# A change to a kernel

A Trainium2 kernel in Tile for eight cores. Each change is traced through the code before it is run; then its result is given, and at the end why.

## The inputs

From the reference program:

~~~python
D_MODEL = 1024
BATCH = 1
SEQ = 512
DEPTH = 2
GRID_W = 64
CTX_LEN = 256
N_MIXERS = 2
NORM_EPS = 1e-6
ATTN_HEADS = 16
ATTN_KV_HEADS = 4
HEAD_DIM = D_MODEL // ATTN_HEADS
ATTN_GROUP = ATTN_HEADS // ATTN_KV_HEADS
Q_WIDTH = ATTN_HEADS * HEAD_DIM
KV_WIDTH = ATTN_KV_HEADS * HEAD_DIM
QKV_WIDTH = Q_WIDTH + 2 * KV_WIDTH
AXIS_DIM = HEAD_DIM // 2
ROPE_THETA = 10000.0
Q_BLOCK = 128
HGRN_WIDTH = D_MODEL
HGRN_EXPAND = 128
HGRN_HEADS = HGRN_WIDTH // HGRN_EXPAND
HGRN_DK = HGRN_EXPAND
HGRN_DV = HGRN_WIDTH // HGRN_HEADS
HGRN_CHUNK = 64
FFN_HIDDEN = ((8 * D_MODEL // 3 + 255) // 256) * 256
N_ATTN_LAYERS = (DEPTH + 1) // 2
N_HGRN_LAYERS = DEPTH // 2
kernel_name = 'hybrid_gqa_hgrn2_adaln_prefix_dit'
_drawn_inputs = setup_float32
def setup_float32(seed: int = 0) -> dict:
    key = jax.random.key(0)
    ks = jax.random.split(key, 19)
    D = D_MODEL
    def nrm(k, shape, scale):
        return jax.random.normal(k, shape, jnp.float32) * scale
    return {
        'x': nrm(ks[0], (BATCH, SEQ, D), 1.0),
        'c': nrm(ks[1], (BATCH, D), 1.0),
        'ctx': nrm(ks[2], (BATCH, CTX_LEN, D), 1.0),
        'c_ctx': nrm(ks[3], (D,), 1.0),
        'ada_w': nrm(ks[4], (DEPTH, D, 6 * D), 0.5 * D ** -0.5),
        'ada_b': nrm(ks[5], (DEPTH, 6 * D), 0.02),
        'norm_mix_w': 1.0 + nrm(ks[6], (DEPTH, D), 0.05),
        'norm_ffn_w': 1.0 + nrm(ks[7], (DEPTH, D), 0.05),
        'attn_w_qkv': nrm(ks[8], (N_ATTN_LAYERS, D, QKV_WIDTH), D ** -0.5),
        'attn_q_norm': 1.0 + nrm(ks[9], (N_ATTN_LAYERS, HEAD_DIM), 0.05),
        'attn_k_norm': 1.0 + nrm(ks[10], (N_ATTN_LAYERS, HEAD_DIM), 0.05),
        'attn_w_o': nrm(ks[11], (N_ATTN_LAYERS, Q_WIDTH, D), Q_WIDTH ** -0.5),
        'hgrn_w_in': nrm(ks[12], (N_HGRN_LAYERS, D, 5 * HGRN_WIDTH), D ** -0.5),
        'hgrn_lb_logits': nrm(ks[13], (DEPTH, HGRN_WIDTH), 0.5),
        'hgrn_out_norm': 1.0 + nrm(ks[14], (N_HGRN_LAYERS, HGRN_WIDTH), 0.05),
        'hgrn_w_o': nrm(ks[15], (N_HGRN_LAYERS, HGRN_WIDTH, D), HGRN_WIDTH ** -0.5),
        'ffn_w_in': nrm(ks[16], (DEPTH, D, 2 * FFN_HIDDEN), D ** -0.5),
        'ffn_w_out': nrm(ks[17], (DEPTH, FFN_HIDDEN, D), FFN_HIDDEN ** -0.5),
        'final_norm_w': 1.0 + nrm(ks[18], (D,), 0.05),
    }
def setup_float32(seed=0):
    import zlib
    import numpy as np
    out = dict(_drawn_inputs(seed))
    spreads = {}
    factors = {'ctx': 3.822,
     'norm_mix_w': 3.68,
     'attn_q_norm': 8.0,
     'attn_k_norm': 8.0,
     'hgrn_out_norm': 7.002,
     'norm_ffn_w': 3.188}
    for name, (base, spread) in spreads.items():
        noise = np.random.default_rng([zlib.crc32(name.encode()), seed]).standard_normal(out[name].shape)
        drawn = base * np.exp(spread * noise) if base else spread * noise
        out[name] = __import__('jax').numpy.asarray(drawn.astype(out[name].dtype))
    for name, factor in factors.items():
        out[name] = (out[name] * factor).astype(out[name].dtype)
    return out
def setup_inputs():
    return {k: jnp.asarray(v).astype(jnp.bfloat16) for k, v in setup_float32(0).items()}
~~~

## The kernel

This version passes the check below. Parts that the changes do not touch are left out, as marked.

~~~python
import ml_dtypes
import numpy as np
import concourse.bass as bass
from concourse import mybir
BF = mybir.dt.bfloat16
F32 = mybir.dt.float32
FR = mybir.dt.float32r
U16 = mybir.dt.uint16
AF = mybir.ActivationFunctionType
OP = mybir.AluOpType
AX = mybir.AxisListType
G8 = [list(range(8))]
S8 = ("core_a", "core_b", "hbm")
EPS = 1e-6
# ... lines 15 to 25 left out
def _rope_tables():
    n, gw, ad = 512, 64, 32
# ... lines 28 to 35 left out
def kernel(tc, ins, outs):
    nc = tc.nc
    V, A, P, T, S = nc.vector, nc.scalar, nc.gpsimd, nc.tensor, nc.sync
# ... lines 39 to 50 left out
    with es:
        W = es.enter_context(tc.sbuf_pool(name="w", bufs=1))
        K = es.enter_context(tc.sbuf_pool(name="k", bufs=1))
        X = es.enter_context(tc.sbuf_pool(name="x", bufs=2))
        PS = es.enter_context(tc.psum_pool(name="ps", bufs=4))
        PB = es.enter_context(tc.psum_pool(name="pb", bufs=2))
        def wt(shape, dt=BF, name=None, tag=None):
            return W.tile(shape, dt, name=name, tag=tag or name)
        def psb(name="mm"):
            return PS.tile([128, 512], F32, tag="mm", name=name)
# ... lines 61 to 64 left out
        h2_all, h3_all, fin_all, r1, o1_all = h1_all, h1_all, h1_all, r0, o0_all
        every = mod_all + o0_all + h1_all + r0
        order = contextlib.ExitStack()
# ... lines 68 to 71 left out
        def gather(dst, src):
            sem = next(sem_iter)
            n = cc.remote_dma_broadcast_einops(dst[:], src, remote_sem=sem, repeat="R p f -> S p R f")
            cc.wait_inc(sem, n, acquire=[dst[:]])
        def alltoall(dst, src):
            sem = next(sem_iter)
            n = cc.remote_dma_broadcast_einops(dst[:], src, remote_sem=sem, rearrange="R p S f -> S p R f")
            cc.wait_inc(sem, n, acquire=[dst[:]])
# ... lines 80 to 85 left out
        A.dma_start(out=vrow1[0:8, :], in_=ins["c"][0, :].rearrange("(c p) -> c p", p=128))
        A.dma_start(out=vrow1[8:16, :], in_=ins["c_ctx"][:].rearrange("(c p) -> c p", p=128))
        identb = wt([128, 128], BF, "identb")
# ... lines 89 to 97 left out
        A.dma_start(out=vrow[32:44, :], in_=ins["ada_b"][:, :].rearrange("l (c p) -> (l c) p", p=128))
        P.dma_start(out=vrow[0:16, :], in_=ins["norm_mix_w"][:, :].rearrange("l (c p) -> (l c) p", p=128))
        P.dma_start(out=vrow[16:32, :], in_=ins["norm_ffn_w"][:, :].rearrange("l (c p) -> (l c) p", p=128))
        A.dma_start(out=vrow[44:52, :], in_=ins["hgrn_out_norm"][0, :].rearrange("(c p) -> c p", p=128))
        P.dma_start(out=vrow[52:60, :], in_=ins["final_norm_w"][:].rearrange("(c p) -> c p", p=128))
        P.dma_start(out=vrow[60:62, :], in_=ins["hgrn_lb_logits"][:, :])
# ... lines 104 to 106 left out
        def load_x(i):
            t = X.tile([128, D], BF, tag="t2k", bufs=7, name=f"x{i}")
            if i >= 2:
                V.tensor_copy(t[0:1, 0:1], mine0[0][0:1, 0, 0:1])
            src = ins["ctx"][0, i * 128:(i + 1) * 128, :] if i < 2 else ins["x"][0, (i - 2) * 128:(i - 1) * 128, :]
# ... lines 112 to 125 left out
        const = wt([128, 512], F32, "const")
# ... lines 127 to 130 left out
        P.dma_start(out=qkw[:, 0, :], in_=ins["attn_q_norm"][0:1, :].partition_broadcast(128))
        P.dma_start(out=qkw[:, 1, :], in_=ins["attn_k_norm"][0:1, :].partition_broadcast(128))
        identr = wt([128, 128], FR, "identr")
        wz = wt([128, 512], BF, "wz")
        V.memset(wz[:], 0.0)
        def warm(n):
            ps = psb("ps_warm")
            for _ in range(n):
                T.matmul(ps[:], identb[:], wz[:], start=True, stop=True)
        wo0 = wt([128, 8, 128], BF, "wo0")
        hwi = wt([128, 8, 5, 128], BF, "hwi")
        wo1 = wt([128, 8, 128], BF, "wo1")
        fwi = [wt([128, 8, 2, 352], BF, "fwi0")]
        fwo = [wt([128, 3, D], BF, f"fwo{l}") for l in range(2)]
        masks = wt([128, 2, 512], U16, "masks")
        def hold(tile_ap, src_ap):
            P.tensor_copy(tile_ap, src_ap)
        def load_ffn(l):
            for au in range(2):
                S.dma_start(
                    out=fwi[l][:, :, au, :],
                    in_=ins["ffn_w_in"][l, :, bass.ds(pid * 352 + au * 2816, 352)].rearrange("(c p) n -> p c n", p=128),
                )
            S.dma_start(out=fwo[l][:, 0:2, :], in_=ins["ffn_w_out"][l, 0:256, :].rearrange("(c p) n -> p c n", p=128))
            S.dma_start(out=fwo[l][0:96, 2, :], in_=ins["ffn_w_out"][l, 256:352, :])
# ... lines 156 to 168 left out
        onesb = wt([128, 128], BF, "onesb")
        P.memset(onesb[:], 1.0)
        mhalf = wt([128, 8], F32, "mhalf")
# ... lines 172 to 184 left out
        sc = wt([128, 8, 2, 2], BF, "silu_c")
# ... lines 186 to 199 left out
        def mod_stage(l):
# ... lines 201 to 206 left out
            psv = ps[:, 0:24].rearrange("p (j x l) -> p j x l", x=2, l=2)
# ... lines 208 to 277 left out
        ps = psb("ps_b4")
# ... lines 279 to 288 left out
        bbc = wt([128, 2, 256], F32, "bbc")
        A.copy(bbc[:].rearrange("p n c -> p (n c)"), psb_[:])
# ... lines 291 to 293 left out
        qT = wt([128, 768], FR, "qT")
        kT = wt([128, 768], FR, "kT")
        vv = wt([128, 6, 64], BF, "vv")
        def qkv_mm(p):
            ps = psb("ps_qkv")
            n = 1 if p == 0 else 0
            for i in range(2):
                for k in range(8):
                    t0 = (2 * p + i) * 128
                    T.matmul(ps[:, i * 256:(i + 1) * 256], xT[:, k, t0:t0 + 128], wr[n][:, k, :], start=k == 0, stop=k == 7)
            return ps
        def qkv_a(p, ps):
            n = 1 if p == 0 else 0
            r = X.tile([128, 2, 256], F32, tag="t2k", bufs=7, name="qkv")
            for i in range(2):
                V.scalar_tensor_tensor(r[:, i, :], ps[:, i * 256:(i + 1) * 256], rsx[:, 2 * p + i:2 * p + i + 1], bbc[:, n, :], OP.mult, OP.add)
            sq = X.tile([128, 2, 192], BF, tag="junk", bufs=1, name="qsq")
            ss = X.tile([128, 6], F32, tag="qss", name="qss")
            for i in range(2):
                for h in range(3):
                    A.activation(sq[:, i, 64 * h:64 * h + 64], r[:, i, 64 * h:64 * h + 64], AF.Square, accum_out=ss[:, 3 * i + h:3 * i + h + 1])
            t1 = X.tile([128, 2, 192], F32, tag="t2k", bufs=7, name="qt1")
            tl = slice(2 * p, 2 * p + 2)
            V.tensor_tensor(t1[:, :, 0:128].rearrange("p i (h d) -> p i h d", h=2), r[:, :, 0:128].rearrange("p i (h d) -> p i h d", h=2),
                            cw[:, tl, 0, :].unsqueeze(2).to_broadcast([128, 2, 2, 64]), OP.mult)
            V.tensor_tensor(t1[:, :, 128:192], r[:, :, 128:192], cw[:, tl, 1, :], OP.mult)
            if p:
                t2 = X.tile([128, 2, 192], F32, tag="t2k", bufs=7, name="qt2")
                for i in range(2):
                    for h, hn_, eng in ((0, 2, V if i else P), (2, 1, V)):
                        ov = t2[:, i, 64 * h:64 * (h + hn_)].rearrange("p (h a b c) -> p h a b c", h=hn_, a=2, b=2)
                        iv = r[:, i, 64 * h:64 * (h + hn_)].rearrange("p (h a b c) -> p h a b c", h=hn_, a=2, b=2)
                        for b in range(2):
                            sv = sw[:, 2 * p + i, 1 if h == 2 else 0, :].rearrange("p (a b c) -> p a b c", a=2, b=2)[:, :, b, :]
                            eng.tensor_tensor(ov[:, :, :, b, :], iv[:, :, :, 1 - b, :], sv.unsqueeze(1).to_broadcast([128, hn_, 2, 16]), OP.mult)
            rsq(ss[:], ss[:], 64)
            P.tensor_copy(vv[:, 2 * p:2 * p + 2, :], r[:, :, 192:256])
            if p:
                V.tensor_tensor(t1[:], t1[:], t2[:], OP.add)
            return t1, ss
        def qkv_b(p, t1, ss):
            qk = X.tile([128, 2, 4, 64], FR, tag="t2k", bufs=7, name="qk")
            V.tensor_tensor(qk[:, 0, 0:3, :], t1[:, 0, :].rearrange("p (h d) -> p h d", h=3),
                            ss[:, 0:3].unsqueeze(2).to_broadcast([128, 3, 64]), OP.mult)
            V.tensor_tensor(qk[:, 1, 0:3, :], t1[:, 1, :].rearrange("p (h d) -> p h d", h=3),
                            ss[:, 3:6].unsqueeze(2).to_broadcast([128, 3, 64]), OP.mult)
            for i in range(2):
                A.activation(qk[:, i, 3, :], t1[:, i, 128:192], AF.Copy, scale=ss[:, 3 * i + 2:3 * i + 3])
            pq = PS.tile([128, 2, 2, 128], FR, tag="mm", name="ps_qkT")
            for i in range(2):
                T.transpose(pq[:, 0, i, :], qk[:, i, 0:2, :].rearrange("p h d -> p (h d)"), identr[:])
                T.transpose(pq[:, 1, i, :], qk[:, i, 2:4, :].rearrange("p h d -> p (h d)"), identr[:])
            A.copy(qT[:, 256 * p:256 * p + 256], pq[:, 0].rearrange("p i n -> p (i n)").bitcast(F32))
            A.copy(kT[:, 256 * p:256 * p + 256], pq[:, 1].rearrange("p i n -> p (i n)").bitcast(F32))
        def attn_scores(i, h):
            ns = 2 if i < 2 else 6
            sl = slice(64 * h, 64 * h + 64)
            sc_ = PB.tile([128, 1024], F32, tag="sc", name="ps_sc")
            n = ns * 128
            for lo in range(0, n, 512):
                hi = min(n, lo + 512)
                T.matmul(sc_[:, lo:hi], qT[sl, i * 128:(i + 1) * 128], kT[sl, lo:hi], start=True, stop=True)
            st = X.tile([128, 4], F32, tag="ast", bufs=4, name="ast")
            V.tensor_reduce(st[:, 1:2], sc_[:, 0:n], AX.X, OP.max, negate=True)
            pr = X.tile([128, 768], BF, tag="t2k", bufs=7, name="prob")
            A.activation(pr[:, 0:n], sc_[:, 0:n], AF.Exp, bias=st[:, 1:2], accum_out=st[:, 2:3])
            return st, pr
        attn_o = {}
        def attn_tr(i, h, st, pr):
# ... lines 363 to 365 left out
            for j in range(ns):
                T.transpose(pT[:, j * 128:(j + 1) * 128], pr[:, j * 128:(j + 1) * 128], identb[:])
            pb = X.tile([128, 768], BF, tag="t2k", bufs=7, name="probT")
            (A.copy if h else V.tensor_copy)(pb[:, 0:n], pT[:, 0:n])
            V.reciprocal(st[:, 3:4], st[:, 2:3])
            return i, h, st, pb
        def attn_pv(i, h, st, pb):
            ns = 2 if i < 2 else 6
            if h == 0:
                attn_o[i] = X.tile([128, 128], BF, tag="o_tm", name="o_tm")
                if i % 2 == 0:
                    attn_o["pay", i // 2] = X.tile([128, 256], BF, tag="opay", name="opay")
            o, pay = attn_o[i], attn_o["pay", i // 2]
            po = psb("ps_o")
            for j in range(ns):
                T.matmul(po[:, 0:64], pb[:, j * 128:(j + 1) * 128], vv[:, j, :], start=j == 0, stop=j == ns - 1)
            V.tensor_scalar(o[:, 64 * h:64 * h + 64], po[:, 0:64], st[:, 3:4], None, OP.mult)
        def attn_oT(i, h):
            if h == 1:
                o, pay = attn_o[i], attn_o["pay", i // 2]
                pT2 = PS.tile([128, 128], BF, tag="mm", name="ps_oT")
                T.transpose(pT2[:], o[:], identb[:])
                A.copy(pay[:, (i % 2) * 128:(i % 2) * 128 + 128], pT2[:])
                if i % 2:
                    gather(o0_all[i // 2], pay[:])
        def payload_a(h, s):
            pay = X.tile([128, 260], BF, tag="pay", name="pay")
            sq = X.tile([128, 256], BF, tag="psq", name="psq")
            A.activation(sq[:], h, AF.Square)
            V.tensor_scalar(pay[:, 0:256], h, s, None, OP.mult)
            return pay, sq
        def payload_b(pay, sq, dst):
            ps = psb("ps_ss")
            for i in range(2):
                T.matmul(ps[:, i:i + 1], sq[:, i * 128:(i + 1) * 128], onesb[:, 0:1], start=True, stop=True)
            V.tensor_copy(pay[:, 256:258], ps[:, 0:2])
            V.tensor_tensor(pay[:, 258:260], ps[:, 0:2], pay[:, 256:258], OP.subtract)
            gather(dst, pay[:])
        def proj_residual(src, wo, h, gate, n):
            ps = psb("ps_y")
            for k in range(8):
                T.matmul(ps[:, 0:n], wo[:, k, :], src(k), start=k == 0, stop=k == 7)
            V.scalar_tensor_tensor(h, ps[:, 0:n], gate, h, OP.mult, OP.add)
        def rstd_tok(hall):
            ss = X.tile([128, 2], F32, tag="rss", name="rss")
            V.tensor_reduce(ss[:], hall[:, :, 256:260].rearrange("p r (x i) -> p i r x", i=2), AX.XY, OP.add)
            rt = X.tile([128, 2], FR, tag="rst", bufs=6, name="rst")
            rsq(rt[:], ss[:], D)
            return rt
        def rstd_bcast(rt):
            ps = psb("ps_rb")
            for i in range(2):
                T.matmul(ps[:, i * 128:(i + 1) * 128], rt[:, i:i + 1].to_broadcast([128, 128]), identr[:], start=True, stop=True)
            rb = X.tile([128, 256], F32, tag="rb", name="rb")
            A.copy(rb[:], ps[:, 0:256])
            return rb
        HT = ((0, 128), (1, 128), (2, 96))
        def ffn_bias(l):
            shb = wt([128, 8, 2], BF, f"shb2_{l}")
            V.tensor_copy(shb[:], mods[l]["sh2"])
            ps = psb("ps_fb")
            for ht, m in HT:
                for au in range(2):
                    o = (ht * 2 + au) * 2
                    for k in range(8):
                        T.matmul(ps[0:m, o:o + 2], fwi[l][:, k, au, ht * 128:ht * 128 + m], shb[:, k, :], start=k == 0, stop=k == 7)
            fb = wt([128, 3, 2, 2], F32, f"fb{l}")
            V.tensor_copy(fb[:, 0:2].rearrange("p t a n -> p (t a n)"), ps[:, 0:8])
            V.tensor_copy(fb[0:96, 2].rearrange("p a n -> p (a n)"), ps[0:96, 8:12])
            fbh = wt([128, 3, 2], F32, f"fbh{l}")
            V.tensor_scalar(fbh[:, 0:2], fb[:, 0:2, 0, :], 0.5, None, OP.mult)
            V.tensor_scalar(fbh[0:96, 2], fb[0:96, 2, 0, :], 0.5, None, OP.mult)
            return fb, fbh
        class Ffn:
            def __init__(self, l, hall, fbs, n, dst):
                self.l, self.hall, self.fbs, self.n, self.dst = l, hall, fbs, n, dst
                self.ps, self.au, self.tt, self.ab = {}, {}, {}, {}
                self.actt = self.sendt = None
            def rs(self):
                self.rt = rstd_tok(self.hall)
            def rb(self):
                self.rbt = rstd_bcast(self.rt)
            def mm(self, ht, aus=(0, 1)):
                m = HT[ht][1]
                if 0 in aus:
                    self.ps[ht] = psb("ps_ff")
                for au in aus:
                    for k in range(8):
                        T.matmul(self.ps[ht][0:m, au * 256:(au + 1) * 256], fwi[self.l][:, k, au, ht * 128:ht * 128 + m],
                                 self.hall[:, k, 0:256], start=k == 0, stop=k == 7)
            def post_a(self, ht):
# ... lines 457 to 459 left out
                au_ = X.tile([128, 2, 256], F32, tag="t2k", bufs=7, name="au")
                V.tensor_tensor(au_[0:m], self.ps[ht][0:m, :].rearrange("p (a t) -> p a t", a=2),
                                self.rbt[0:m, :].unsqueeze(1).to_broadcast([m, 2, 256]), OP.mult)
                ab = X.tile([128, 256], BF, tag="silu", bufs=4, name="ab")
                tt = X.tile([128, 256], BF, tag="silu", bufs=4, name="tt")
                A.activation(tt[0:m, :], au_[0:m, 0, :], AF.Tanh, scale=0.5, bias=fbh[0:m, ht, n:n + 1])
                A.activation(ab[0:m, :], au_[0:m, 0, :], AF.Identity, bias=fb[0:m, ht, 0, n:n + 1])
                self.au[ht], self.tt[ht], self.ab[ht] = au_, tt, ab
            def post_b(self, ht):
                m = HT[ht][1]
                tt, ab, au_ = self.tt[ht], self.ab[ht], self.au[ht]
                if self.actt is None:
                    self.actt = X.tile([128, 3, 256], BF, tag="act", name="act")
                V.scalar_tensor_tensor(tt[0:m, :], tt[0:m, :], 1.0, ab[0:m, :], OP.add, OP.mult)
                V.scalar_tensor_tensor(self.actt[0:m, ht, :], au_[0:m, 1, :], self.fbs[0][0:m, ht, 1, self.n:self.n + 1], tt[0:m, :], OP.add, OP.mult)
            def out(self, c):
                if self.sendt is None:
                    self.sendt = X.tile([128, 8, 256], BF, tag="send", name="send")
                ps = psb("ps_fo")
                for d in range(2):
                    for ht, m in HT:
                        T.matmul(ps[:, d * 256:(d + 1) * 256], fwo[self.l][0:m, ht, (2 * c + d) * 128:(2 * c + d + 1) * 128],
                                 self.actt[0:m, ht, :], start=ht == 0, stop=ht == 2)
                (A.copy if c % 2 else V.tensor_copy)(self.sendt[:, 2 * c:2 * c + 2, :].rearrange("p c n -> p (c n)"), ps[:])
                if c == 3:
                    alltoall(self.dst, self.sendt[:])
        def ffn_sum(r, h, gate):
            ps = psb("ps_rs")
            for k in range(8):
                T.matmul(ps[:, 0:256], identb[:], r[:, k, :], start=k == 0, stop=k == 7)
            V.scalar_tensor_tensor(h, ps[:, 0:256], gate, h, OP.mult, OP.add)
# ... lines 491 to 495 left out
        def gl(p):
            return 1 if p == 0 else 0
        stash = {}
        def wo_a0(p):
            proj_residual(lambda k: o0_all[p][:, k, :], wo0, hp(p), g1[0][:, gl(p):gl(p) + 1], 256)
            stash["w", p] = payload_a(hp(p), s2o[0][:, gl(p):gl(p) + 1])
        def wo_b0(p):
            payload_b(*stash["w", p], h1_all[p])
        def sum_a0(p):
            ffn_sum(r0[p], hp(p), g2[0][:, gl(p):gl(p) + 1])
            stash["s", p] = payload_a(hp(p), s1o[:, gl(p):gl(p) + 1])
        def sum_b0(p):
            payload_b(*stash["s", p], h2_all[p])
# ... lines 509 to 514 left out
        pss.append(qkv_mm(2))
        sum_x(4)
        qa.append(qkv_a(1, pss[1]))
# ... lines 518 to 520 left out
        fb0 = ffn_bias(0)
        qa.append(qkv_a(2, pss[2]))
# ... lines 523 to 526 left out
        hold(adaw[1][0:1, 0, 0:1], vv[0:1, 0, 0:1])
        load_group2()
        P.tensor_copy(hT[:], xT[:, bass.ds(ppid, 1), :].rearrange("p o t -> p (o t)").bitcast(F32))
        F = [Ffn(0, h1_all[p], fb0, gl(p), r0[p]) for p in range(3)]
# ... lines 531 to 533 left out
        def mod1():
            mod_use(1)
            g1.append(own_gate(1, 16, "g1_1"))
            g2.append(own_gate(1, 40, "g2_1", 0.5))
            s2o.append(own(mods[1]["s2"], "s2o_1"))
            return own(mods[1]["s1"], "s1o_1")
        for step in range(nu + 3):
# ... lines 541 to 558 left out
            if step == 12:
                F[0].mm(0, (1,))
                F[0].rb()
                s1o = mod1()
                m1 = mods[1]
            if step == 13:
                wo_a0(1)
                F[0].mm(1)
                F[0].post_a(0)
            if step == 14:
                wo_b0(1)
        fno = wt([128, 1], F32, "fno")
        V.tensor_copy(fno[:], fnorm[:, bass.ds(vpid, 1)])
        F[0].mm(2)
        F[0].post_a(1)
        F[0].post_b(0)
        F[0].post_a(2)
        F[0].post_b(1)
        F[0].post_b(2)
        F[1].rs()
        F[1].mm(0)
        F[0].out(0)
        F[0].out(1)
        wo_a0(2)
        F[0].out(2)
        F[0].out(3)
        wo_b0(2)
        ap2 = wt([128, 24, 512], BF, "arest_pads", tag="big2")
        arest = [ap2[:, 6 * d:6 * d + 6] for d in range(2)]
        pad12 = ap2[:, 12:24]
        adiag = [wt([128, 512], BF, f"adiag{d}", tag="qT" if d == 0 else "kT") for d in range(2)]
# ... lines 590 to 597 stand in the diff
        F[1].post_a(1)
        F[1].post_b(0)
        F[1].post_a(2)
        F[1].post_b(1)
        F[1].post_b(2)
        F[2].rs()
        F[2].mm(0)
        F[1].out(0)
        sum_a0(0)
        F[1].out(1)
        F[1].out(2)
        sum_b0(0)
        F[1].out(3)
        F[2].rb()
        F[2].mm(1)
        F[2].post_a(0)
        F[2].mm(2)
        F[2].post_a(1)
        F[2].post_b(0)
# ... lines 617 to 624 stand in the diff
        V.tensor_copy(shb1[:], m1["sh1"])
        hbr = wt([2, 640], FR, "hbr", tag="big0")
        ps = psb("ps_hb")
        for k in range(8):
            T.matmul(ps[0:2, :], shb1[:, k, :], hwi[:, k, 0:4, :].rearrange("p j n -> p (j n)"), start=k == 0, stop=k == 7)
        A.copy(hbr[:, 0:512], ps[0:2, :])
        ps = psb("ps_vb")
        for k in range(8):
            T.matmul(ps[0:2, 0:128], shb1[:, k, :], hwi[:, k, 4, :], start=k == 0, stop=k == 7)
        A.copy(hbr[:, 512:640], ps[0:2, 0:128])
        hb = wt([128, 4, 2], F32, "hb")
        hbh = wt([128, 4, 2], F32, "hbh")
        bv = wt([128, 2, 128], F32, "bv")
        F[2].out(0)
        sum_a0(1)
        F[2].out(1)
        F[2].out(2)
        sum_b0(1)
        F[2].out(3)
        ps = psb("ps_hbT")
        for j in range(4):
            T.matmul(ps[:, 2 * j:2 * j + 2], hbr[:, j * 128:(j + 1) * 128], identr[0:2, 0:2], start=True, stop=True)
        for n in range(2):
            T.matmul(ps[:, 128 + n * 128:256 + n * 128], identr[0:2, n:n + 1].to_broadcast([2, 128]), hbr[:, 512:640], start=True, stop=True)
        V.tensor_copy(hb[:].rearrange("p j n -> p (j n)"), ps[:, 0:8])
        V.tensor_scalar(hbh[:].rearrange("p j n -> p (j n)"), ps[:, 0:8], 0.5, None, OP.mult)
        V.tensor_copy(bv[:].rearrange("p n c -> p (n c)"), ps[:, 128:384])
        lb = wt([128, 5], F32, "lb")
        V.tensor_tensor(lb[:, 0:1], lbl[:, 0:1], lbl[:, 1:2], OP.subtract)
        V.tensor_scalar(lb[:, 0:1], lb[:, 0:1], 80.0, None, OP.min)
        A.activation(lb[:, 0:1], lb[:, 0:1], AF.Exp)
        V.tensor_scalar(lb[:, 0:1], lb[:, 0:1], 1.0, None, OP.add)
        V.reciprocal(lb[:, 1:2], lb[:, 0:1])
        V.tensor_scalar(lb[:, 2:3], lb[:, 1:2], -1.0, 1.0, OP.mult, OP.add)
        V.tensor_scalar(lb[:, 2:3], lb[:, 2:3], 0.5, None, OP.mult)
        V.tensor_scalar(lb[:, 3:4], lb[:, 1:2], LB_FLOOR, lb[:, 2:3], OP.max, OP.add)
        V.tensor_scalar(lb[:, 4:5], lb[:, 2:3], -1.0, None, OP.mult)
        oml, lbf, noml = lb[:, 2:3], lb[:, 3:4], lb[:, 4:5]
        sgw = wt([128, 4, 768], F32, "sgw", tag="big0")
        sg = [sgw[:, d] for d in range(2)]
        gw = [sgw[:, 2 + d] for d in range(2)]
        kk = [wt([128, 768], BF, f"kk{d}") for d in range(2)]
# ... lines 667 to 848 stand in the diff
            proj_residual(lambda k: o1_all[p][:, k, :], wo1, hp(p + 1), g1[1][:, 0:1], 256)
            pays.append(payload_a(hp(p + 1), s2o[1][:, 0:1]))
            if p:
                warm(2)
            payload_b(*pays[p], h3_all[p])
        dump("hmid1", hT[:])
        def sum_a1(p):
            ffn_sum(r1[p], hp(p + 1), g2[1][:, 0:1])
            stash["t", p] = payload_a(hp(p + 1), fno[:, 0:1])
        def sum_b1(p):
            payload_b(*stash["t", p], fin_all[p])
        warm(8)
        for g in G:
            g.rs()
            g.mm(0)
            if g is G[1]:
                for c in range(4):
                    G[0].out(c)
            g.rb()
            g.mm(1)
            g.post_a(0)
            g.mm(2)
            g.post_a(1)
            g.post_b(0)
            g.post_a(2)
            g.post_b(1)
            g.post_b(2)
        warm(2)
# ... lines 877 to 883 left out
        for p in range(2):
            if p:
                sum_a1(1)
                warm(2)
                sum_b1(1)
                warm(6)
            rt = rstd_tok(fin_all[p])
            for i in range(2):
                ps = PS.tile([128, 8, 128], BF, tag="mm", name="ps_fT")
                for c in range(8):
                    T.transpose(ps[:, c, :], fin_all[p][:, c, i * 128:(i + 1) * 128], identb[:])
                ot = X.tile([128, D], BF, tag="t2k", bufs=7, name="ot")
                if i:
                    A.activation(ot[:], ps[:].rearrange("p c n -> p (c n)"), AF.Copy, scale=rt[:, i:i + 1].bitcast(F32))
                else:
                    V.tensor_scalar(ot[:], ps[:].rearrange("p c n -> p (c n)"), rt[:, i:i + 1].bitcast(F32), None, OP.mult)
                t0 = 256 * p + 128 * i
                S.dma_start(out=out[0, t0:t0 + 128, :], in_=ot[:])
        order.close()
~~~

## The check

Each version is built for the chip and then run in the instruction-level simulator with its race detector on. The run must end, and the outputs must be finite and agree with the reference within bounds. A version can fail by a data race, a semaphore race, a deadlock, NaN or inf, wrong values, a read of memory that it has not written, or a refusal by the build. The simulator fills memory that was never written with NaN and refuses most reads of bytes that still belong to an earlier tile. Tile gives a tile its slot at its first write; tiles of one tag take their slots in the order in which the code first writes them, while other ready work may be reordered; a deadlock over slots is found when the kernel is built. The race detector takes semaphore waits and drains, with what follows from them, as order. Queue order serves between TensorE's matmuls and transposes, except in the row-tile case below; on another engine it does not order a compute instruction's write after an earlier compute instruction's read, whatever the distance. It also counts as data races, when nothing orders them, two engines on one PSUM bank and 32-partition quadrant, reads included; two matmuls from different row tiles of one tiling mode into one bank and quadrant; and two Pool instructions in which different Q7 cores both read or both write the same 16 partitions, the cores being counted from each operand's start partition. A wait on an engine's compute instruction covers its earlier compute instructions. Most reads of SBUF or PSUM bytes last written under another tensor's name are refused, padding included.

## Change 1, to the kernel above

~~~diff
--- before.py
+++ after.py
@@ -590,8 +590,8 @@
         F[1].rb()
         F[1].mm(1)
         F[1].post_a(0)
-        for i in range(6):
-            P.memset(pad12[:, i, :], 0.0)
+        for d in range(2):
+            P.memset(pad12[:, 7 * d, :], 0.0)
         for k in range(8):
             P.tensor_scalar(wo1[:, k, :], wo1[:, k, :], onorm[:, k:k + 1], None, OP.mult)
         F[1].mm(2)
@@ -617,8 +617,6 @@
         F[2].post_a(2)
         F[2].post_b(1)
         F[2].post_b(2)
-        for i in range(6, 12):
-            P.memset(pad12[:, i, :], 0.0)
         for d in range(2):
             P.memset(adiag[d][:], 0.0)
         shb1 = wt([128, 8, 2], BF, "shb1")
@@ -667,182 +665,309 @@
         qgv = wt([128, 1792], BF, "qgv", tag="qkvh")
         qh, gh = qgv[:, 0:512], qgv[:, 512:1024]
         vh = qgv[:, 1024:1792].rearrange("p (j n) -> p j n", j=6)
-        def hin(p):
-            n = gl(p)
-            hn = h2_all[p]
-            t0 = 256 * p
-            rt = rstd_tok(hn)
-            ps = psb("ps_z")
-            for d in range(2):
-                for k in range(8):
-                    T.matmul(ps[:, d * 256:(d + 1) * 256], hwi[:, k, 2 + d, :], hn[:, k, 0:256], start=k == 0, stop=k == 7)
-            psv = psb("ps_v")
-            for i in range(2):
-                for k in range(8):
-                    T.matmul(psv[:, i * 128:(i + 1) * 128], hn[:, k, i * 128:(i + 1) * 128], hwi[:, k, 4, :], start=k == 0, stop=k == 7)
-            rb = rstd_bcast(rt)
-            rb2 = rb[:].unsqueeze(1).to_broadcast([128, 2, 256])
-            tz = X.tile([128, 2, 256], F32, tag="t2k", bufs=7, name="tz")
-            V.tensor_tensor(tz[:], ps[:].rearrange("p (a t) -> p a t", a=2), rb2, OP.mult)
-            for d in range(2):
-                A.activation(sg[d][:, t0:t0 + 256], tz[:, d, :], AF.Tanh, scale=0.5, bias=hbh[:, 2 + d, n:n + 1])
-                V.tensor_scalar(kk[d][:, t0:t0 + 256], sg[d][:, t0:t0 + 256], noml, oml, OP.mult, OP.add)
-            for i in range(2):
-                V.scalar_tensor_tensor(vh[:, 2 * p + i, :], psv[:, i * 128:(i + 1) * 128], rt[:, i:i + 1].bitcast(F32), bv[:, n, :], OP.mult, OP.add)
-            if p > 0:
-                ps = psb("ps_qg")
-                for d in range(2):
-                    for k in range(8):
-                        T.matmul(ps[:, d * 256:(d + 1) * 256], hwi[:, k, d, :], hn[:, k, 0:256], start=k == 0, stop=k == 7)
-                tq = X.tile([128, 2, 256], F32, tag="t2k", bufs=7, name="tq")
-                V.tensor_tensor(tq[:], ps[:].rearrange("p (a t) -> p a t", a=2), rb2, OP.mult)
-                A.activation(qh[:, t0 - 256:t0], tq[:, 0, :], AF.Identity, bias=hb[:, 0, n:n + 1])
-                A.activation(gh[:, t0 - 256:t0], tq[:, 1, :], AF.Tanh, scale=0.5, bias=hbh[:, 1, n:n + 1])
-        hin(0)
-        sum_a0(2)
-        warm(4)
-        sum_b0(2)
-        hin(1)
-        hin(2)
-        fwi.append(wt([128, 8, 2, 352], BF, "fwi1"))
-        hold(fwi[1][0:1, 0, 0, 0:1], qh[0:1, 511:512])
-        load_ffn(1)
-        order.close()
-        A.activation(sgw[:, 2:4, :].rearrange("p d t -> p (d t)"), sgw[:, 0:2, :].rearrange("p d t -> p (d t)"), AF.Ln, scale=oml, bias=lbf)
         cls = wt([128, 1552], F32, "cls", tag="big3")
         cl = [cls[:, 0:772], cls[:, 772:1288]]
         cx = cls[:, 1288:1548]
         for t in (cl[0], cl[1], cx):
             P.memset(t[:, 0:1], 0.0)
-        def scan(dst, g, n):
-            V.tensor_tensor_scan(dst, onesb[:, 0:1].to_broadcast([128, n]), g, 0.0, OP.mult, OP.add)
-        scan(cl[0][:, 1:769], gw[0], 768)
-        scan(cl[1][:, 1:513], gw[1][:, 256:768], 512)
-        scan(cx[:, 1:257], gw[1][:, 0:256], 256)
+        def scan(c, g, lo, hi):
+            V.tensor_tensor_scan(c[:, 1 + lo:1 + hi], onesb[:, 0:1].to_broadcast([128, hi - lo]), g, c[:, lo:lo + 1] if lo else 0.0, OP.mult, OP.add)
+        def logs(d, lo, hi):
+            A.activation(gw[d][:, lo:hi], sg[d][:, lo:hi], AF.Ln, scale=oml, bias=lbf)
+        hs = {}
+        def hin_mm(p):
+            hn = h2_all[p]
+            hs["rt", p] = rstd_tok(hn)
+            hs["z", p] = ps = psb("ps_z")
+            for d in range(2):
+                for k in range(8):
+                    T.matmul(ps[:, d * 256:(d + 1) * 256], hwi[:, k, 2 + d, :], hn[:, k, 0:256], start=k == 0, stop=k == 7)
+            hs["v", p] = psv = psb("ps_v")
+            for i in range(2):
+                for k in range(8):
+                    T.matmul(psv[:, i * 128:(i + 1) * 128], hn[:, k, i * 128:(i + 1) * 128], hwi[:, k, 4, :], start=k == 0, stop=k == 7)
+            hs["rb", p] = rstd_bcast(hs["rt", p])
+        def hin_qg(p):
+            hn = h2_all[p]
+            hs["q", p] = ps = psb("ps_qg")
+            for d in range(2):
+                for k in range(8):
+                    T.matmul(ps[:, d * 256:(d + 1) * 256], hwi[:, k, d, :], hn[:, k, 0:256], start=k == 0, stop=k == 7)
+        def hin_z(p):
+            n = gl(p)
+            t0 = 256 * p
+            tz = X.tile([128, 2, 256], F32, tag="t2k", bufs=7, name="tz")
+            V.tensor_tensor(tz[:], hs["z", p][:].rearrange("p (a t) -> p a t", a=2), hs["rb", p][:].unsqueeze(1).to_broadcast([128, 2, 256]), OP.mult)
+            for d in range(2):
+                A.activation(sg[d][:, t0:t0 + 256], tz[:, d, :], AF.Tanh, scale=0.5, bias=hbh[:, 2 + d, n:n + 1])
+        def hin_k(p):
+            t0 = 256 * p
+            for d in range(2):
+                V.tensor_scalar(kk[d][:, t0:t0 + 256], sg[d][:, t0:t0 + 256], noml, oml, OP.mult, OP.add)
+        def hin_v(p):
+            n = gl(p)
+            for i in range(2):
+                V.scalar_tensor_tensor(vh[:, 2 * p + i, :], hs["v", p][:, i * 128:(i + 1) * 128], hs["rt", p][:, i:i + 1].bitcast(F32), bv[:, n, :], OP.mult, OP.add)
+        def hin_tq(p):
+            tq = hs["tq", p] = X.tile([128, 2, 256], F32, tag="t2k", bufs=7, name="tq")
+            V.tensor_tensor(tq[:], hs["q", p][:].rearrange("p (a t) -> p a t", a=2), hs["rb", p][:].unsqueeze(1).to_broadcast([128, 2, 256]), OP.mult)
+        def hin_q(p):
+            A.activation(qh[:, 256 * p - 256:256 * p], hs["tq", p][:, 0, :], AF.Identity, bias=hb[:, 0, 0:1])
+        def hin_g(p):
+            A.activation(gh[:, 256 * p - 256:256 * p], hs["tq", p][:, 1, :], AF.Tanh, scale=0.5, bias=hbh[:, 1, 0:1])
+        hin_mm(0)
+        hin_z(0)
+        hin_k(0)
+        hin_v(0)
+        sum_a0(2)
+        warm(4)
+        sum_b0(2)
+        hin_mm(1)
+        hin_z(1)
+        hin_qg(1)
+        hin_k(1)
+        hin_v(1)
+        for d in range(2):
+            logs(d, 0, 512)
+        hin_tq(1)
+        hin_q(1)
+        hin_g(1)
+        scan(cl[0], gw[0][:, 0:512], 0, 512)
+        scan(cl[1], gw[1][:, 256:512], 0, 256)
+        hin_mm(2)
+        scan(cx, gw[1][:, 0:256], 0, 256)
+        hin_z(2)
+        hin_qg(2)
+        hin_v(2)
+        hin_k(2)
+        for d in range(2):
+            logs(d, 512, 768)
+        hin_tq(2)
+        hin_q(2)
+        fwi.append(wt([128, 8, 2, 352], BF, "fwi1"))
+        hold(fwi[1][0:1, 0, 0, 0:1], qh[0:1, 511:512])
+        load_ffn(1)
         lat = [cl[0][:, 257:769], cl[1][:, 0:512]]
         def refs(d, start, step, n):
             base = (256 if d == 0 else 0) + start
             return cl[d][:, base:base + (n - 1) * step + 1:step]
-        npad = 0
-        pads = {}
+        LV = (16, 32, 64, 128, 256)
+        h5 = lambda name: X.tile([128, 512], BF, tag="h1k", bufs=10, name=name)
+        lv = [{}, {}]
         for d in range(2):
-            for B in (64, 32, 16):
-                for r in ("q", "k"):
-                    pads[d, B, r] = pad12[:, npad]
-                    npad += 1
-        tot = wt([128, 1], F32, "tot")
-        nref = wt([128, 2], F32, "nref")
-        V.tensor_scalar(nref[:, 0:1], cl[0][:, 256:257], -1.0, None, OP.mult)
+            for i, B in enumerate(LV[:3]):
+                lv[d][B] = (pad12[:, 6 * d + 2 * i], pad12[:, 6 * d + 2 * i + 1])
         po = PB.tile([128, 1024], F32, tag="sc", name="ps_oh")
+        pin = PB.tile([128, 1024], F32, tag="sc", name="ps_in")
         first = [True]
         def av(lhsT, rhs, lo, hi):
             T.matmul(po[:, lo:hi], lhsT, rhs, start=first[0], stop=False, skip_group_check=True)
             first[0] = False
         vl = lambda j: vh[:, 2 + j, :]
+        chunk = lambda j: slice(j * 128, (j + 1) * 128)
         for d in range(2):
-            k_lat = kk[d][:, 256:768]
-            e = X.tile([128, 512], BF, tag="h1k", bufs=10, name="e_cq")
-            qc = X.tile([128, 512], BF, tag="h1k", bufs=10, name="qc")
-            kc = X.tile([128, 256], BF, tag="h1k", bufs=10, name="kc")
+            T.matmul(pin[:, 512 * d:512 * d + 512], identb[:], wz[:], start=True, stop=False, skip_group_check=True)
+        warm(12)
+        st_ = [{}, {}]
+        dmw = wt([128, 2, 6, 32], F32, "dmw", tag="const")
+        epw = wt([128, 2, 6, 32], BF, "epw", tag="bbc")
+        def mids(d):
+            return refs(d, 8, 16, 32)
+        def s_dd(d, eng):
+            dd = st_[d]["dd"] = X.tile([128, 512], F32, tag="t2k", bufs=7, name="dd")
+            eng.tensor_tensor(dd[:].rearrange("p (b n) -> p b n", b=32), lat[d].rearrange("p (b n) -> p b n", b=32),
+                              mids(d).unsqueeze(2).to_broadcast([128, 32, 16]), OP.subtract)
+        def s_dm(d, eng):
+            for i, B in enumerate(LV):
+                nb = 256 // B
+                eng.tensor_tensor(dmw[:, d, i, :].rearrange("p (b m) -> p b m", b=nb), mids(d).rearrange("p (b m) -> p b m", b=nb),
+                                  refs(d, B, 2 * B, nb).unsqueeze(2).to_broadcast([128, nb, B // 8]), OP.subtract)
+            end = cl[0][:, 256:257] if d == 0 else cl[1][:, 512:513]
+            eng.tensor_tensor(dmw[:, d, 5, :], mids(d), end.to_broadcast([128, 32]), OP.subtract)
+        def s_e(d):
+            ep, en = h5("ep"), h5("en")
+            A.activation(ep[:], st_[d]["dd"][:], AF.Exp)
+            A.activation(en[:], st_[d]["dd"][:], AF.Exp, scale=-1.0)
+            st_[d]["e"] = (ep, en)
+        def s_em(d):
+            dm = dmw[:, d].rearrange("p l b -> p (l b)")
+            V.scalar_tensor_tensor(dm, dm, -1.0, dm, OP.mult, OP.min)
+            A.activation(epw[:, d].rearrange("p l b -> p (l b)"), dm, AF.Exp)
+        def s_qk(d):
+            ep, en = st_[d]["e"]
+            qf, kf = h5("qf"), h5("kf")
+            V.tensor_tensor(qf[:], qh, (en if d else ep)[:], OP.mult)
+            V.tensor_tensor(kf[:], kk[d][:, 256:768], (ep if d else en)[:], OP.mult)
+            st_[d]["f"] = (qf, kf)
+        def s_lv(d, B, eng=V):
+            qf, kf = st_[d]["f"]
+            nb, m, i = 256 // B, B // 16, LV.index(B)
+            if B not in lv[d]:
+                lv[d][B] = (h5("lvl")[:], h5("lvr")[:])
+            w = lambda a: a.rearrange("p (b h m n) -> p b h m n", b=nb, h=2, m=m)
+            for x, src in ((0, qf if d else kf), (1, kf if d else qf)):
+                f = epw[:, d, i, :].rearrange("p (b h m) -> p b h m", b=nb, h=2)[:, :, x]
+                eng.tensor_tensor(w(lv[d][B][x])[:, :, x], w(src[:])[:, :, x], f.unsqueeze(3).to_broadcast([128, nb, m, 16]), OP.mult)
+        def s_kc(d):
             e2 = X.tile([128, 256], BF, tag="h1k", bufs=10, name="e_ck")
+            kc = st_[d]["kc"] = X.tile([128, 256], BF, tag="h1k", bufs=10, name="kc")
             if d == 0:
-                A.activation(e[:], lat[0], AF.Exp, bias=nref[:, 0:1])
                 A.activation(e2[:], cl[0][:, 1:257], AF.Exp, scale=-1.0, bias=cl[0][:, 256:257])
             else:
-                A.activation(e[:], lat[1], AF.Exp, scale=-1.0, bias=cl[1][:, 512:513])
                 A.activation(e2[:], cx[:, 0:256], AF.Exp)
-            V.tensor_tensor(qc[:], qh, e[:], OP.mult)
-            V.tensor_tensor(kc[:], kk[d][:, 0:256], e2[:], OP.mult)
-            for j in range(2):
-                ps = psb("ps_ac")
-                T.matmul(ps[:], kc[:, j * 128:(j + 1) * 128], qc[:], start=True, stop=True)
-                (A.copy if j else V.tensor_copy)(arest[d][:, j, :], ps[:])
-                av(vh[:, j, :], arest[d][:, j, :], 0, 512)
-            big = {}
-            for B in (256, 128, 64, 32, 16):
-                nb = 256 // B
-                dd = X.tile([128, 512], F32, tag="t2k", bufs=7, name="dd")
-                (P if B in (64, 16) else V).tensor_tensor(
-                    dd[:].rearrange("p (b n) -> p b n", b=nb),
-                    lat[d].rearrange("p (b n) -> p b n", b=nb),
-                    refs(d, B, 2 * B, nb).unsqueeze(2).to_broadcast([128, nb, 2 * B]), OP.subtract)
-                ee = X.tile([128, 512], BF, tag="h1k", bufs=10, name="ee")
-                ddv = dd[:].rearrange("p (b h n) -> p b h n", b=nb, h=2)
-                eev = ee[:].rearrange("p (b h n) -> p b h n", b=nb, h=2)
-                A.activation(eev[:, :, 0, :], ddv[:, :, 0, :], AF.Exp, scale=-1.0)
-                A.activation(eev[:, :, 1, :], ddv[:, :, 1, :], AF.Exp)
-                if B >= 128:
-                    qt = X.tile([128, 512], BF, tag="h1k", bufs=10, name="qt")
-                    kt = X.tile([128, 512], BF, tag="h1k", bufs=10, name="kt")
-                    qt, kt = qt[:], kt[:]
-                    big[B] = (qt, kt)
-                else:
-                    qt, kt = pads[d, B, "q"], pads[d, B, "k"]
-                qi, ki = (1, 0) if d == 0 else (0, 1)
-                w = lambda a: a.rearrange("p (b h n) -> p b h n", b=nb, h=2)
-                V.tensor_tensor(w(qt)[:, :, qi, :], w(qh)[:, :, qi, :], eev[:, :, qi, :], OP.mult)
-                V.tensor_tensor(w(kt)[:, :, ki, :], w(k_lat)[:, :, ki, :], eev[:, :, ki, :], OP.mult)
-            dd = X.tile([128, 512], F32, tag="t2k", bufs=7, name="dd")
-            V.tensor_tensor(dd[:].rearrange("p (b n) -> p b n", b=32), lat[d].rearrange("p (b n) -> p b n", b=32),
-                            refs(d, 8, 16, 32).unsqueeze(2).to_broadcast([128, 32, 16]), OP.subtract)
-            ep = X.tile([128, 512], BF, tag="h1k", bufs=10, name="ep")
-            en = X.tile([128, 512], BF, tag="h1k", bufs=10, name="en")
-            A.activation(ep[:], dd[:], AF.Exp)
-            A.activation(en[:], dd[:], AF.Exp, scale=-1.0)
-            qf = X.tile([128, 512], BF, tag="h1k", bufs=10, name="qf")
-            kf = X.tile([128, 512], BF, tag="h1k", bufs=10, name="kf")
-            V.tensor_tensor(qf[:], qh, (ep if d == 0 else en)[:], OP.mult)
-            V.tensor_tensor(kf[:], k_lat, (en if d == 0 else ep)[:], OP.mult)
-            psd = psb("ps_diag")
+            P.tensor_tensor(kc[:], kk[d][:, 0:256], e2[:], OP.mult)
+        def s_qc(d):
+            qc = st_[d]["qc"] = h5("qc")
+            V.tensor_tensor(qc[:].rearrange("p (b n) -> p b n", b=32), st_[d]["f"][0][:].rearrange("p (b n) -> p b n", b=32),
+                            epw[:, d, 5, :].unsqueeze(2).to_broadcast([128, 32, 16]), OP.mult)
+        def m_diag(d):
+            qf, kf = st_[d]["f"]
+            ps = st_[d]["psd"] = psb("ps_diag")
             for j in range(4):
-                c = slice(j * 128, (j + 1) * 128)
-                T.matmul(psd[:, c], kf[:, c], qf[:, c], start=True, stop=True)
-            V.copy_predicated(adiag[d][:], masks[:, d, :], psd[:])
+                T.matmul(ps[:, chunk(j)], kf[:, chunk(j)], qf[:, chunk(j)], start=True, stop=True)
+        def c_diag(d):
+            V.copy_predicated(adiag[d][:], masks[:, d, :], st_[d]["psd"][:])
+        def a_diag(d):
             for j in range(4):
-                av(vl(j), adiag[d][:, j * 128:(j + 1) * 128], j * 128, (j + 1) * 128)
+                av(vl(j), adiag[d][:, chunk(j)], j * 128, (j + 1) * 128)
+        def qk_of(d, B):
+            l, r = lv[d][B]
+            return (l, r) if d else (r, l)
+        def m_in(d, B):
+            q, k = qk_of(d, B)
+            o = 512 * d
+            for b in range(256 // B):
+                lo = 2 * B * b
+                ql, kl = (lo, lo + B) if d else (lo + B, lo)
+                kn = B
+                if B == 16:
+                    kl, kn = lo, 32
+                r = kl % 128
+                T.matmul(pin[r:r + kn, o + ql:o + ql + B], k[:, kl:kl + kn], q[:, ql:ql + B], start=False, stop=False, skip_group_check=True)
+        def m_128(d):
+            q, k = qk_of(d, 128)
+            ps = st_[d]["p128"] = psb("ps_128")
+            for x in range(2):
+                T.matmul(ps[:, chunk(x)], k[:, chunk(2 * x + d)], q[:, chunk(2 * x + 1 - d)], start=True, stop=True, skip_group_check=True)
+        def m_256(d):
+            q, k = qk_of(d, 256)
+            ps = st_[d]["p256"] = psb("ps_256")
+            for x in range(2):
+                T.matmul(ps[:, 256 * x:256 * x + 256], k[:, chunk(2 * d + x)], q[:, 256 * (1 - d):256 * (2 - d)], start=True, stop=True, skip_group_check=True)
+        def m_ctx(d, j):
+            ps = st_[d]["pc", j] = psb("ps_ac")
+            T.matmul(ps[:], st_[d]["kc"][:, chunk(j)], st_[d]["qc"][:], start=True, stop=True)
+        def cp(eng, dst, src):
+            (A.copy if eng is A else V.tensor_copy)(dst, src)
+        def c_in(d, eng):
+            cp(eng, arest[d][:, 2, :], pin[:, 512 * d:512 * d + 512])
+        def c_128(d, eng):
+            cp(eng, arest[d][:, 4, 0:256], st_[d]["p128"][:, 0:256])
+        def c_256(d, eng):
+            cp(eng, arest[d][:, 3, :], st_[d]["p256"][:])
+        def c_ctx(d, j, eng):
+            cp(eng, arest[d][:, j, :], st_[d]["pc", j][:])
+        def a_in(d):
             for j in range(4):
-                ps = psb("ps_ar")
-                c = slice(j * 128, (j + 1) * 128)
-                T.matmul(ps[:, c], pads[d, 64, "k"][:, c], pads[d, 64, "q"][:, c], start=True, stop=False, skip_group_check=True)
-                for B in (32, 16):
-                    for b in range(128 // (2 * B)):
-                        lo = 2 * B * b
-                        cc_ = slice(j * 128 + lo, j * 128 + lo + 2 * B)
-                        T.matmul(ps[lo:lo + 2 * B, cc_], pads[d, B, "k"][:, cc_], pads[d, B, "q"][:, cc_],
-                                 start=False, stop=False, skip_group_check=True)
-                lo, hi = j * 128, (j + 1) * 128
-                if (j % 2 == 0) == (d == 0):
-                    o_ = j + 1 if d == 0 else j - 1
-                    T.matmul(ps[:, o_ * 128:(o_ + 1) * 128], big[128][1][:, c], big[128][0][:, o_ * 128:(o_ + 1) * 128],
-                             start=True, stop=True, skip_group_check=True)
-                    lo, hi = min(lo, o_ * 128), max(hi, (o_ + 1) * 128)
-                if (j < 2) == (d == 0):
-                    t0 = 256 if d == 0 else 0
-                    T.matmul(ps[:, t0:t0 + 256], big[256][1][:, c], big[256][0][:, t0:t0 + 256],
-                             start=True, stop=True, skip_group_check=True)
-                    lo, hi = min(lo, t0), max(hi, t0 + 256)
-                (A.copy if j % 2 else V.tensor_copy)(arest[d][:, 2 + j, lo:hi], ps[:, lo:hi])
-                av(vl(j), arest[d][:, 2 + j, lo:hi], lo, hi)
-        oq = X.tile([128, 512], BF, tag="h1k", bufs=10, name="oq")
-        A.activation(oq[:], po[:, 0:512], AF.Square)
-        ps = psb("ps_oss")
-        for j in range(4):
-            T.matmul(ps[:, j:j + 1], oq[:, j * 128:(j + 1) * 128], onesb[:, 0:1], start=True, stop=True)
-        oss = wt([128, 4], F32, "oss")
-        ort = wt([128, 4], FR, "ort")
-        V.tensor_scalar(oss[:], ps[:, 0:4], 4.0 / 128.0, 4.0 * EPS, OP.mult, OP.add)
-        P.tensor_tensor(ort[:], oss[:], mhalf[:, 0:4], OP.pow)
-        ps = psb("ps_orb")
-        for j in range(4):
-            T.matmul(ps[:, j * 128:(j + 1) * 128], ort[:, j:j + 1].to_broadcast([128, 128]), identr[:], start=True, stop=True)
-        orr = X.tile([128, 512], F32, tag="t2k", bufs=7, name="orr")
-        V.scalar_tensor_tensor(orr[:], gh, 1.0, ps[:], OP.add, OP.mult)
-        opay = X.tile([128, 512], BF, tag="h1k", bufs=10, name="opay1")
-        V.tensor_tensor(opay[:], po[:, 0:512], orr[:], OP.mult)
+                av(vl(j), arest[d][:, 2, chunk(j)], j * 128, (j + 1) * 128)
+        def a_128(d):
+            for x in range(2):
+                t0 = (2 * x + 1 - d) * 128
+                av(vl(2 * x + d), arest[d][:, 4, chunk(x)], t0, t0 + 128)
+        def a_256(d):
+            for x in range(2):
+                av(vl(2 * d + x), arest[d][:, 3, 256 * x:256 * x + 256], 256 * (1 - d), 256 * (2 - d))
+        def a_ctx(d, j):
+            av(vh[:, j, :], arest[d][:, j, :], 0, 512)
+        scan(cl[0], gw[0][:, 512:768], 512, 768)
+        s_dd(0, V)
+        s_dm(0, P)
+        s_e(0)
+        s_kc(0)
+        scan(cl[1], gw[1][:, 512:768], 256, 512)
+        s_dd(1, V)
+        s_dm(1, P)
+        s_em(0)
+        s_qk(0)
+        m_diag(0)
+        s_e(1)
+        s_em(1)
+        s_kc(1)
+        hin_g(2)
+        s_qc(0)
+        m_ctx(0, 0)
+        m_ctx(0, 1)
+        c_ctx(0, 0, A)
+        c_ctx(0, 1, A)
+        s_lv(0, 256)
+        m_256(0)
+        a_ctx(0, 0)
+        a_ctx(0, 1)
+        c_256(0, A)
+        c_diag(0)
+        s_lv(0, 16)
+        m_in(0, 16)
+        s_lv(0, 32)
+        m_in(0, 32)
+        a_256(0)
+        s_lv(0, 64)
+        m_in(0, 64)
+        c_in(0, A)
+        s_lv(0, 128)
+        m_128(0)
+        a_diag(0)
+        c_128(0, A)
+        s_qk(1)
+        m_diag(1)
+        a_in(0)
+        s_qc(1)
+        m_ctx(1, 0)
+        m_ctx(1, 1)
+        c_ctx(1, 0, A)
+        c_ctx(1, 1, A)
+        a_128(0)
+        s_lv(1, 256)
+        m_256(1)
+        c_diag(1)
+        c_256(1, A)
+        a_ctx(1, 0)
+        a_ctx(1, 1)
+        s_lv(1, 16)
+        m_in(1, 16)
+        s_lv(1, 32)
+        m_in(1, 32)
+        a_256(1)
+        s_lv(1, 64)
+        m_in(1, 64)
+        c_in(1, A)
+        s_lv(1, 128)
+        m_128(1)
+        a_diag(1)
+        c_128(1, V)
+        fb1 = ffn_bias(1)
+        a_in(1)
+        a_128(1)
         for p in range(2):
-            gather(o1_all[p], opay[:, 256 * p:256 * p + 256])
-        order.enter_context(tc.manual_schedule())
-        fb1 = ffn_bias(1)
+            c = slice(256 * p, 256 * p + 256)
+            oq = X.tile([128, 256], BF, tag="h1k", bufs=10, name="oq")
+            A.activation(oq[:], po[:, c], AF.Square)
+            ps = psb("ps_oss")
+            for i in range(2):
+                T.matmul(ps[:, i:i + 1], oq[:, i * 128:(i + 1) * 128], onesb[:, 0:1], start=True, stop=True)
+            oss = X.tile([128, 2], F32, tag="rss", name="oss")
+            ort = hs["ort", p] = X.tile([128, 2], FR, tag="rst", bufs=6, name="ort")
+            V.tensor_scalar(oss[:], ps[:, 0:2], 4.0 / 128.0, 4.0 * EPS, OP.mult, OP.add)
+            P.tensor_tensor(ort[:], oss[:], mhalf[:, 0:2], OP.pow)
+        for p in range(2):
+            c = slice(256 * p, 256 * p + 256)
+            ps = psb("ps_orb")
+            for i in range(2):
+                T.matmul(ps[:, i * 128:(i + 1) * 128], hs["ort", p][:, i:i + 1].to_broadcast([128, 128]), identr[:], start=True, stop=True)
+            orr = X.tile([128, 256], F32, tag="t2k", bufs=7, name="orr")
+            V.scalar_tensor_tensor(orr[:], gh[:, c], 1.0, ps[:, 0:256], OP.add, OP.mult)
+            opay = X.tile([128, 256], BF, tag="h1k", bufs=10, name="opay1")
+            V.tensor_tensor(opay[:], po[:, c], orr[:], OP.mult)
+            gather(o1_all[p], opay[:])
         G = [Ffn(1, h3_all[p], fb1, 0, r1[p]) for p in range(2)]
         pays = []
         for p in range(2):
~~~

### Trace

1. Hunks in order.
 - Pad memsets: twelve `P.memset(pad12[:, i, :])` become two, on indices 0 and 7 (`7 * d`).
 - The second memset loop goes. The `adiag` memsets stay.
 - `hin` is split into `hin_mm/z/k/v/qg/tq/q/g`. `cls` (tag `big3`) is allocated earlier, and scans and logs run in pieces.
 - `order.close()` and the later `order.enter_context(tc.manual_schedule())` both go.
 - The level loop becomes `s_*`, `m_*`, `c_*`, `a_*`. New tiles are `pin` (PB tag `sc`), `dmw` (tag `const`) and `epw` (tag `bbc`).
 - The output norm is split into halves on tags `rss`, `rst`, `h1k`; `fb1` moves earlier.

2. Is every pad byte that is read also written? `lv[d][B] = (pad12[6d+2i], pad12[6d+2i+1])`, with i=0 for B=16.
 - At d=0, `qk_of` gives k = left = index 0. At d=1 it gives k = right = index 7. These are the two zeroed tiles.
 - `m_in` at B=16 reads `k[:, lo:lo+32]`: one half comes from `s_lv`, the other from the memset.
 - q is read only at `ql:ql+16`. At d=0 that is lo+16, half 1 of the right tile, which `s_lv` writes with x=1. At d=1 it is lo, half 0 of the left tile.
 - B=32 and B=64 read k only over B columns, in the written half. No unwritten byte is read here.

3. The large levels use `h5` tiles that are only half written.
 - `m_128(0)` reads k chunks 0, 2 and q chunks 1, 3; with 256-column blocks these are halves 0 and 1. `m_128(1)` mirrors it.
 - `m_256(0)` reads k chunks 0, 1 and q 256:512; d=1 reads chunks 2, 3 and q 0:256. All are written.
 - `c_128` copies 0:256, which both matmuls filled. The second `start=True` clears bits, not data, as the Trainium skill's page on PSUM states.

4. Accumulation in `pin`: each bank (512*d) first receives `identb` × `wz` with `start=True`, so it holds zeros with all bits set.
 - B=16: r = 0, 32, 64, 96 with 32 rows. B=32: r = 0, 64 (d=0) or 32, 96 (d=1). B=64: r = 0 or 64. These start partitions are legal column tiles.
 - Bits set per quadrant do no harm, because every later matmul adds onto zero or onto its own disjoint block. For d=0, B=16 fills columns lo+16..lo+31 of each 32-block, B=32 columns 32–63 of each 64, B=64 columns 64–127 of each 128; rows are the matching keys.
 - All use K=128, so one row tile. `c_in(0, A)` reads bank 0 while d=1 writes bank 1.

5. Is the factored arithmetic equal to the old one? Old q at d=0: q·exp(lat−ref).
 - New: qf = q·exp(lat−mid), times exp(−|mid−ref|). In the second half mid−ref ≤ 0, so the product agrees. In the first half kf = k·exp(mid−lat) times exp(ref−mid) agrees too.
 - At d=1 qf uses `en`, giving exp(mid−lat)·exp(ref−mid), and k is mirrored.
 - `OP.mult` by −1 then `OP.min` gives −|dm|.
 - Row 5 uses cl[0][256] or cl[1][512], as `nref` and the old bias did.
 - Row shapes: nb·(B/8) = 32 for every level, so `dmw` is fully written before `s_em`.
 - `ep` and `en` have the same exponents as the old diagonal, so overflow is no worse. One or two more bf16 roundings appear, small against bounds of this kind.

6. Scans: `cl[0]` gets columns 1–512, then 513–768 starting from `c[:, 512:513]`. `cl[1]` gets 1–256, then 257–512 from column 256. `cx` gets 1–256; column 0 of each is memset. The pointer start is a [128,1] F32 operand, and the Trainium skill's VectorE page speaks of a `tensor_tensor_scan` with a pointer scalar. `logs(d, 0, 512)` and `logs(d, 512, 768)` precede their scans. `kk` 0:256 and 256:768 precede `s_kc` and `s_qk`.

7. PSUM slots. PB has two `sc` tiles, `po` and `pin`, and no third follows in the printed code. The `mm` tag has four.
 - Per hin: z, v, rb, with z read before `hin_qg` allocates.
 - Peak of the middle part: `psd`, `pc0`, `pc1` = 3; then `psd` with `p256`. With manual order kept, each reader stands before the fifth writer.

8. `h1k` has 10 slots. First writes: ep0, en0, e2, kc0, qf0, kf0, ep1, en1, e2, kc1, qc0, lvl256, lvr256, lvl128, lvr128.
 - Does the fifteenth wait on qf0, which it reads itself? That would hold in a strict ring. Slots come from the free pool, and ep0, en0, e2, kc0, qc0 and the 256 pair are already past their last readers. About five are live (qf0, kf0, ep1, en1, kc1).
 - `t2k`: tq2, dd0, dd1 are live together, under 7. `rb` has two; rb0 is dead before rb2.

9. Borrowed tags: `dmw` is 1536 bytes in the 2048 of `const`; `epw` is 768 in the 2048 of `bbc`, last read in `qkv_a`. Later readers of `const` and earlier tenants of `big3` lie in omitted lines. `cls` is now written before `sum_a0(2)`, whose printed operands are `r0`, `hT`, `g2`, `s1o`, `identb`.

10. `po`: the first `av` is `a_ctx(0, 0)` over 0:512, so `start=True` covers the whole bank.
 - Could A's `oq` for p=1 meet V's `opay` for p=0 in that bank? `ps_oss` for p=1 waits on `oq`; `ps_orb` for p=0 comes later on TensorE; `orr` waits on `ps_orb` and precedes `opay`. The wait on TensorE's later matmul covers the earlier one, so the reads are ordered.

11. Remote writes: still two gathers into `o1_all`, taking semaphores in the same sequence. h3 overwrites `h1_all` on peers only after every peer's `opay`, which follows all its hin matmuls on TensorE. `gh` is complete after `hin_g(2)`, before `orr`.

12. Pool additions (`s_dm`, `kc`, `pow`) use SBUF only, all from partition 0, so cores stay on their own partitions. `s_lv` has three free dimensions, like the rope code. `fb1` reads `fwi[1]` after `load_ffn(1)`.

13. Weighing: no fault found. The riskiest new access is `m_in` at B=16 reading the 32-wide key block; `P.memset(pad12[:, 7 * d, :], 0.0)` closes it on both directions. Remaining doubt lies in slot reuse under manual order and in the omitted tag tenants. The forecast is that the version passes.

Verdict before the run: it passes the check (chance of passing: 83 in 100).

### Result

The version passed the check.

## Why change 1 passed

A near version produced NaN or inf:

~~~text
concourse.bass_interp.WorkerFailure: Worker process crashed during simulation: 1 (exit code 1), 2 (exit code 1), 3 (exit code 1), 4 (exit code 1), 5 (exit code 1), 6 (exit code 1), 7 (exit code 1), 8 (exit code 1)
Worker 1 raised bass_rust.NonfiniteError: dt.float32@dmw_1804_set:[[384, 128], [1, 192]]_acted has 1981 nonfinite elements, 8.060709635416668%
(The other workers' errors are in this exception's `raised`, and on stderr.)
~~~

From that version to this one:

~~~diff
--- before.py
+++ after.py
@@ -592,5 +592,5 @@
         F[1].post_a(0)
         for d in range(2):
-            P.memset(pad12[:, 6 * d + 1 - d, :], 0.0)
+            P.memset(pad12[:, 7 * d, :], 0.0)
         for k in range(8):
             P.tensor_scalar(wo1[:, k, :], wo1[:, k, :], onorm[:, k:k + 1], None, OP.mult)
@@ -771,5 +771,5 @@
         st_ = [{}, {}]
         dmw = wt([128, 2, 6, 32], F32, "dmw", tag="const")
-        epw = wt([128, 2, 2, 6, 32], BF, "epw", tag="bbc")
+        epw = wt([128, 2, 6, 32], BF, "epw", tag="bbc")
         def mids(d):
             return refs(d, 8, 16, 32)
@@ -791,6 +791,7 @@
             st_[d]["e"] = (ep, en)
         def s_em(d):
-            for x, sc_ in enumerate((-1.0, 1.0)):
-                A.activation(epw[:, d, x], dmw[:, d], AF.Exp, scale=sc_)
+            dm = dmw[:, d].rearrange("p l b -> p (l b)")
+            V.scalar_tensor_tensor(dm, dm, -1.0, dm, OP.mult, OP.min)
+            A.activation(epw[:, d].rearrange("p l b -> p (l b)"), dm, AF.Exp)
         def s_qk(d):
             ep, en = st_[d]["e"]
@@ -806,5 +807,5 @@
             w = lambda a: a.rearrange("p (b h m n) -> p b h m n", b=nb, h=2, m=m)
             for x, src in ((0, qf if d else kf), (1, kf if d else qf)):
-                f = epw[:, d, x, i, :].rearrange("p (b h m) -> p b h m", b=nb, h=2)[:, :, x]
+                f = epw[:, d, i, :].rearrange("p (b h m) -> p b h m", b=nb, h=2)[:, :, x]
                 eng.tensor_tensor(w(lv[d][B][x])[:, :, x], w(src[:])[:, :, x], f.unsqueeze(3).to_broadcast([128, nb, m, 16]), OP.mult)
         def s_kc(d):
@@ -819,5 +820,5 @@
             qc = st_[d]["qc"] = h5("qc")
             V.tensor_tensor(qc[:].rearrange("p (b n) -> p b n", b=32), st_[d]["f"][0][:].rearrange("p (b n) -> p b n", b=32),
-                            epw[:, d, 1 - d, 5, :].unsqueeze(2).to_broadcast([128, 32, 16]), OP.mult)
+                            epw[:, d, 5, :].unsqueeze(2).to_broadcast([128, 32, 16]), OP.mult)
         def m_diag(d):
             qf, kf = st_[d]["f"]
@@ -883,9 +884,9 @@
         s_dm(0, P)
         s_e(0)
-        s_em(0)
         s_kc(0)
         scan(cl[1], gw[1][:, 512:768], 256, 512)
         s_dd(1, V)
         s_dm(1, P)
+        s_em(0)
         s_qk(0)
         m_diag(0)
~~~

The place most likely to break is the block factor. `dmw` holds mid minus reference for every 16-column group. Because `cl` falls along the sequence, in the five level rows this difference is positive in the first half of each block and negative in the second; row 5 has one sign throughout, negative at d=0 and positive at d=1.

The near version ran `AF.Exp` over all of `dmw[:, d]` at scale −1 and again at +1. Each pass therefore also exponentiated the half that `s_lv` never selects, and one of the two passes exponentiated a row 5 that `s_qc` never reads. There the exponent is positive, and across wide blocks or row 5 it can pass the F32 range.

The message fits: 192 is 6·32, 384 is 2·192, and 1981 of 128·192 = 24576 is 8.06 percent. It names `dmw` as read by the activation, with the d=0 half likely.

The passing version computes `V.scalar_tensor_tensor(dm, dm, -1.0, dm, OP.mult, OP.min)`, which is −|dm|. No exponent behind `epw` exceeds zero, and step 5's algebra shows that the needed halves keep their value. The message reports the activation's own result, so a nonfinite element there fails whether or not a later instruction reads it.

The near version also zeroed pad tiles 1 and 6, while `m_in` at B=16 reads keys in tiles 0 and 7. That would likely have been refused next; not run.

On a chip. No chip run of this version is shown, and a pass in the simulator leaves that open.

The trace in hindsight. The forecast was right. Step 5 decided it: it derived −|dm| and checked both directions and row 5. It did so for equality, though, and raised overflow only for `ep` and `en`, so the risk of exponentiating the unused half was not named. Step 2 closed the pad risk correctly, by tiles 0 and 7.

The counts 1536, 768, nb·(B/8) = 32 and fifteen `h1k` tiles recount as stated.

Step 9 rested on left-out tenants of `const` and `big3`. Steps 7 and 8 rested on manual order, whose opening is left out. Step 5 guessed that the rounding fits the unprinted bounds. The pass settles these for the simulator.

To carry over. When a decay product is refactored into exponentials taken over a whole tile, check the sign of the exponent in the parts that are never used as well, since this checker stopped at the activation's nonfinite result before anything read it. Check also that a zero fill names the tile whose full width is read.
